# A change to a kernel

A Trainium2 kernel in raw Bass. Each change is traced through the code before it is run; then its result is given, and at the end why.

## The inputs

From the reference program:

~~~python
D_MODEL = 1024
BATCH = 1
SEQ = 512
DEPTH = 2
N_MIXERS = 4
HEAD_DIM = 64
N_HEADS = D_MODEL // HEAD_DIM
SWA_KV_HEADS = 4
SWA_WINDOW = 128
SWA_BLOCK = 128
NSA_KV_GROUPS = 2
NSA_CMP_LEN = 32
NSA_CMP_STRIDE = 16
NSA_SEL_LEN = 64
NSA_TOPK = 8
NSA_WINDOW = 512
NSA_QBLOCK = 64
NSA_FORCE_BONUS = 1.0e4
GLA_HEADS = 4
GLA_DK = D_MODEL // 2
GLA_DV = D_MODEL
GLA_GATE_RANK = 16
GLA_TAU = 16.0
GLA_CHUNK = 64
POOL_WINDOWS = (2, 4, 8, 16)
POOL_GROUP = D_MODEL // 4
MEM_LEN = 256
XATTN_HEADS = 4
FFN_DIM = 2816
DN_ALPHA = (2 * DEPTH) ** 0.25
DN_BETA = (8 * DEPTH) ** -0.25
LN_EPS = 1e-5
NEG_INF = -1e30
SWA_IN = N_HEADS * HEAD_DIM + 2 * SWA_KV_HEADS * HEAD_DIM
NSA_IN = N_HEADS * HEAD_DIM + 6 * NSA_KV_GROUPS * HEAD_DIM + 3 * N_HEADS
GLA_IN = 2 * GLA_DK + 2 * GLA_DV + GLA_GATE_RANK
kernel_name = 'hybrid_interleaved_deepnorm_macaron_block'
~~~

The reference program's inputs, by name, type and shape:

~~~text
x: float32 [1, 512, 1024]
mem: float32 [1, 256, 1024]
ln_g: float32 [2, 4, 1024]
ln_b: float32 [2, 4, 1024]
ffn1_w_gate: float32 [2, 1024, 2816]
ffn1_w_up: float32 [2, 1024, 2816]
ffn1_w_down: float32 [2, 2816, 1024]
ffn2_w_gate: float32 [2, 1024, 2816]
ffn2_w_up: float32 [2, 1024, 2816]
ffn2_w_down: float32 [2, 2816, 1024]
xattn_w_q: float32 [2, 1024, 1024]
xattn_w_kv: float32 [2, 1024, 2048]
xattn_w_o: float32 [2, 1024, 1024]
swa_w_in: float32 [1, 1024, 1536]
swa_sinks: float32 [1, 16]
swa_w_out: float32 [1, 1024, 1024]
nsa_w_in: float32 [1, 1024, 1840]
nsa_cmp_pos: float32 [1, 2, 32, 64]
nsa_cmp_w1: float32 [1, 2, 32, 64, 64]
nsa_cmp_w2: float32 [1, 2, 64, 64]
nsa_w_out: float32 [1, 1024, 1024]
gla_w_in: float32 [0, 1024, 3088]
gla_w_gate2: float32 [0, 16, 512]
gla_b_gate: float32 [0, 512]
gla_norm_g: float32 [0, 256]
gla_w_out: float32 [0, 1024, 1024]
pool_w: float32 [0, 4, 256, 256]
pool_scale: float32 [0, 1024]
~~~

## The kernel

This version passes the check below. Parts that the changes do not touch are left out, as marked.

~~~python
from contextlib import ExitStack
import numpy as np
import concourse.bass as bass
from concourse import mybir
ALU = mybir.AluOpType
ACT = mybir.ActivationFunctionType
AX = mybir.AxisListType
F32 = mybir.dt.float32
F32R = mybir.dt.float32r
I32 = mybir.dt.int32
P = 128
D = 1024
KC = D // P
SEQ = 512
NT = SEQ // P
MEM = 256
DEPTH = 2
HEADS = 16
FFN = 2816
FPARTS = (8, 7, 7)
NPAIR = sum(FPARTS)
NCMP = SEQ // 16 - 1
EPS = 1e-5
ALPHA = (2 * DEPTH) ** 0.25
MASKED = -1.0e34
# ... lines 26 to 32 stand in the diff
X_PARTS = (0, 1, 2, 4, 6, 8)
LAST = (3, 4, 5, 6, 7)
FILL = {0: ((0, 0, 1), (0, 1, 1), (0, 2, 2), (0, 4, 2), (0, 6, 1)),
        1: ((0, 7, 1), (0, 8, 2), (0, 10, 2), (0, 12, 2), (0, 14, 2)),
        2: ((1, 0, 1), (1, 1, 1), (1, 2, 1)),
        3: ((1, 3, 1), (1, 4, 1)),
        4: ((1, 5, 1), (1, 6, 1)),
        5: ((1, 8, 2), (1, 10, 2), (1, 12, 2), (1, 14, 2), (1, 7, 1))}
FILL_BEHIND = {1: (1, 3), 3: (3,), 4: (3,), 5: (1, 4)}
X_BANK = {0: (6, 4), 1: (6, 4), 4: (6, 5), 5: (6, 4)}
FILL_BANK = (5, 7)
MEMORY = {0: 1, 1: 2, 3: 3, 4: 4, 5: 5}
TOKENS = {"swa": {0: 1, 1: 2, 2: 3}, "nsa": {1: 2, 3: 3}}
OUT_BANK = (7, 6, 5)
UP_BANK = (2, 3, 4, 5)
FIRST_BANK = (2, 3, 4)
S_BANK = (4, 5, 6)
T_BANK = {"swa": (2, 3), "nsa": (2, 3, 1), "x": (2, 3)}
O_BANK = {"swa": (0,), "nsa": (0,), "x": (0, 1)}
SEEN = {"swa": ((3, 2, 1, 0),), "nsa": ((3, 2), (1, 0))}
TURNS = 6
Q_BANK = {"swa": (1, 7), "nsa": (7, 7)}
NSA_TOKENS = 2 * P + 3 * HEADS
NSA_Q = (-10, -7, -6, -4, -3, -2, -1, 1)
WITHIN = {"swa": (-1, 0, 1, 2, 4, 6), "nsa": (-10, -7, -6, -3, 7, 10, 13)}
SWA_Q = (-4, -4, -3, -2, 0, 0, 1, 2)
B_MEAN, B_RSTD, B_SHIFT, B_VAR = 0, 1, 2, 3
def head_pairs(kind):
    if kind == "swa":
        return [(i, i + 4) if e == 0 else (8 + i, 12 + i) for i in range(4) for e in range(2)]
    return [(c, c + 8) for c in range(8)]
def slope(head):
    return float(2.0 ** (-8.0 * (head + 1) / HEADS))
class Stage:
    def __init__(self, kind, layer, ln):
        self.kind, self.layer, self.ln = kind, layer, ln
        self.up, self.out, self.fill = [], [], []
# ... lines 70 to 80 left out
class Group:
    def __init__(self, count, n, pair, part, first, gate, up, base):
        self.count, self.n, self.pair, self.part, self.first = count, n, pair, part, first
        self.gate, self.up, self.base = gate, up, base
        self.i = pair - max(first, WHOLE)
# ... lines 86 to 89 left out
class Mixer:
    def __init__(self, kind):
# ... lines 92 to 96 left out
        for p in range(8):
            self.base.append(len(self.units))
            first = len(self.values)
            for br in (("swa",) if kind == "swa" else ("sel", "cmp", "win")):
# ... lines 101 to 110 left out
                for j in (3, 2, 1, 0):
                    need = n0 + 7 - 2 * j
                    whole = len(self.queries(j)) <= 2
                    for parts in ([[(0, j), (1, j)]] if whole else [[(0, j)], [(1, j)]]):
                        late = parts[0][0] if j == 0 and not whole else 0
# ... lines 116 to 120 left out
            self.values[first:] = sorted(self.values[first:], key=lambda v: v[-1].at)
# ... lines 122 to 127 left out
        self.after = [v[-1].at + behind for v in self.values]
# ... lines 129 to 175 left out
def plan():
# ... lines 177 to 181 left out
    for ln in range(NLN):
        layer, which = divmod(ln, 4)
        kind = ("ffn", ("swa", "nsa")[layer % 2], "x", "ffn")[which]
        st = Stage(kind, layer, ln)
        st.fill0 = fills
        if kind == "ffn":
            st.s0, st.g0, st.p0, st.groups = len(sizes), count, NPAIR * len([s for s in stages if s.kind == "ffn"]), []
            for part, nf in enumerate(FPARTS):
                st.up.append([(slab(), slab()) for _ in range(nf)])
                st.out.append([slab(nf) for _ in range(KC)])
                h0 = sum(FPARTS[:part])
                mine = [Group(count + p - max(h0, WHOLE), count - st.g0 + p - max(h0, WHOLE), p, part, h0,
                              *st.up[part][p - h0], st.s0 % SLOTS) for p in range(max(h0, WHOLE), h0 + nf)]
# ... lines 195 to 210 left out
def build(nc, io):
# ... lines 212 to 214 left out
    with ExitStack() as ctx:
# ... lines 216 to 220 left out
        x_hi = sb("x_hi", [P, KC, SEQ], F32R)
        x_lo = sb("x_lo", [P, KC, SEQ], F32R)
# ... lines 223 to 247 left out
        gated = [f2[:, 512 * i:512 * (i + 1)] for i in range(2)]
        hidden = [f2[:, 1024 + 512 * i:1536 + 512 * i] for i in range(2)]
# ... lines 250 to 272 left out
        comb = {1: (x_hi[:, 0:4, half[1]], x_lo[:, 0:4, half[1]]), 2: (rows4[0], rows4[1]), 3: (rows4[2], rows4[3]),
# ... lines 274 to 298 left out
        bank = [ctx.enter_context(nc.psum_tensor(f"bank{i}", [P, 512], F32)) for i in range(8)]
# ... lines 300 to 303 left out
        slab_done = sem("slab_done")
# ... lines 305 to 349 left out
        diff_ready, comb_hi, comb_lo = sem("diff_ready"), sem("comb_hi"), sem("comb_lo")
        of_pairs = {k: sem(k) for k in ("gated", "hidden", "hhi", "hlo")}
        for st in stages:
            if st.kind == "ffn":
                names = ()
            elif st.kind == "x":
                names = ("qhi", "qlo", "s", "nm", "p", "rinv", "pn", "t", "hi", "lo", "pv", "ohi", "olo")
            else:
                names = ("sink",) * (st.kind == "swa") + ("khi", "klo", "vhi", "vlo", "qhi", "qlo", "s", "add", "p", "rinv", "pn", "t", "ta", "td",
                         "pv", "ohi", "olo", "chain")
                if st.kind == "nsa":
                    names += ("stk", "stk2", "c1", "bsb", "hsum", "gelu", "c2", "chi", "clo", "gexp", "gate",
                              "zero", "post", "gated")
# ... lines 363 to 371 left out
        for st in ffns:
            for g in sum(st.groups, []):
                grouped[g.gate], grouped[g.up] = g, g
            for part in st.out:
                for j, s in enumerate(part):
                    turned_slot[s] = (st.s0 + j) % SLOTS
        def slot(s):
            return turned_slot.get(s, s % SLOTS)
        def plain(s):
            return s + 1 - len([x for x in grouped if x <= s])
        def same_slot(s):
            return max((x for x in range(s) if x not in grouped and slot(x) == slot(s)), default=None)
        def wait_lo(engine, s):
# ... lines 385 to 387 left out
            else:
                engine.wait_ge(lo_ready, plain(s) - before)
# ... lines 390 to 437 left out
        def _(sp):
            rows = {7: 0, 8: 0}
            for s, n in enumerate(sizes):
                if s >= RAW and s - RAW in grouped:
                    g = grouped[s - RAW]
                    if s - RAW == g.gate:
# ... lines 444 to 461 left out
        def _(pool):
            at = [0]
            def feed(upto):
                while at[0] <= min(upto, total - 1):
# ... lines 466 to 469 left out
                    pool.wait_ge(hi_ready, plain(s))
# ... lines 471 to 499 left out
            def base(st, j):
                pool.tensor_tensor(t[:, j, :], x_hi[:, j, :].bitcast(F32), x_lo[:, j, :].bitcast(F32),
                                   ALU.add).then_inc(base_in, 1)
            def gate_rest(g):
                pool.wait_ge(gate_hi, g.count + 1)
                hi, lo = w_gate(g)
                for i in range(2):
                    c = slice(512 * i, 512 * i + 512)
                    pool.tensor_tensor(lo[:, c], raw_half(g.gate, i), hi[:, c].bitcast(F32),
                                       ALU.subtract).then_inc(gate_lo, 1)
            def ffn(st):
                feed(st.up[0][WHOLE - 1][1])
# ... lines 512 to 524 left out
            def out_bases(st, scratch, count, load=None):
                first = st.out[0][0]
                feed(first + 2)
                pool.wait_ge(scratch, count)
                for j in range(KC):
                    base(st, j)
                    if j == 2 or j >= 4:
                        feed(first + max(j, 3))
# ... lines 533 to 538 left out
            def mixer(st):
                z, M = st.sem, mixers[st.kind]
                order = kv_order(st.kind)
                if st.kind == "nsa":
                    pool.wait_ge(slab_done, plain(st.slab[order[0]] - 1))
# ... lines 544 to 561 left out
                for n in range(M.n + 1):
# ... lines 563 to 571 left out
                    if u.br == "cmp":
                        pool.tensor_tensor(r8.rearrange("p (a b h) -> p a b h", a=2, b=2),
                                           q8.rearrange("p (a b h) -> p a b h", a=2, b=2),
                                           gates[:, :, 2 * u.p:2 * u.p + 2].rearrange("p (b a) h -> p a b h", a=2),
                                           ALU.mult).then_inc(z["gated"], 1)
                        pool.wait_ge(z["gated"], u.p + 1)
# ... lines 578 to 604 left out
            def norm(st):
                first = (st.fill[-1][2] if st.fill else st.out[-1])[-1] + 1
                for j in range(KC):
                    if j == 0:
                        feed(first + (2 if len(st.fill) < 3 else 1))
                    elif j == 1:
                        feed(first + 2)
                    elif j == 6:
                        feed(first + 3)
                    pool.wait_ge(x_full, kept(stages[st.ln + 1], j))
                    pool.tensor_tensor(x_lo[:, j, :], t[:, j, :], x_hi[:, j, :].bitcast(F32),
# ... lines 616 to 632 left out
        def _(act):
            at = [0]
            def feed(upto):
                while at[0] <= min(upto, total - 1):
# ... lines 637 to 641 left out
                    if same_slot(s) is not None:
                        act.wait_ge(slab_done, plain(same_slot(s)))
# ... lines 644 to 662 left out
            for k in range(KC):
                act.wait_ge(x_in[(0, 1, 2, 2, 3, 3, 4, 4)[k]], 16)
                act.activation(x_hi[:, k, :], t[:, k, :], ACT.Copy).then_inc(xhi_ready, 1)
                if k == 0:
                    feed(0)
            feed(1)
            act.dma_start(lng[:], io["ln_g"]).then_inc(consts_in, 16)
            act.dma_start(lnb[:], io["ln_b"]).then_inc(consts_in, 16)
            act.dma_start(sinks[:], io["sinks"]).then_inc(consts_in, 16)
            act.dma_start(cw2[:], io["cmp_w2"]).then_inc(consts_in, 16)
            def memory_in():
                act.dma_start(mem_raw, io["mem"]).then_inc(mem_in, 16)
            def memory_round(n):
                act.wait_ge(mem_in, 16 * n)
                act.activation(mem_hi, mem_raw, ACT.Copy).then_inc(mem_hi_ready, 1)
            def ffn(st):
                z = st.sem
                def gate(pair):
                    act.wait_ge(slab_done, plain(st.up[0][pair][0]))
                    if pair >= 2:
                        act.wait_ge(z["hidden"], st.p0 + pair - 1)
                    act.activation(gated[pair % 2], bank[UP_BANK[2 * pair % 4]][:], ACT.Silu).then_inc(z["gated"], 1)
                def hi(pair, first):
                    act.wait_ge(z["hidden"], st.p0 + pair + 1)
                    act.activation(h_hi[:, pair - first, :], hidden[pair % 2], ACT.Copy).then_inc(z["hhi"], 1)
                def comb_round(i, order):
                    act.wait_ge(diff_ready, 4 * ffns.index(st) + order + 1)
                    act.activation(comb[i][0], diff[i - 1], ACT.Copy).then_inc(comb_hi, 1)
                def gate_round(g):
                    landed(act, g.gate)
                    if g.i:
                        act.wait_ge(m2, g.count)
# ... lines 695 to 708 stand in the diff
                    landed(act, g.up)
                    if g.i >= 2:
                        act.wait_ge(m4, g.count - 1)
                    else:
                        act.wait_ge(slab_done, plain(st.out[g.part - 1][7] if g.part else st.s0 + 3))
                    act.activation(w_up(g)[0], raw_half(g.up, 1), ACT.Copy).then_inc(up_hi, 1)
                def keep1(g):
                    act.wait_ge(m1, g.count + 1)
                    act.activation(snaps(g, 0), bank_a(g)[:, 0:256], ACT.Copy).then_inc(snap1, 1)
                def keep2(g):
                    act.wait_ge(m6, g.count + 1)
                    act.activation(snaps(g, 1), bank_a(g)[:, 0:256], ACT.Copy).then_inc(snap2, 1)
                def keep3(g):
                    act.wait_ge(m5, g.count + 1)
                    act.activation(snaps(g, 2), bank_a(g)[:, 0:256], ACT.Copy).then_inc(snap3, 1)
                def silu_first(g):
                    act.wait_ge(first_out, g.count + 1)
                    own = gated[g.pair % 2][:, half[0]]
                    act.activation(own, own, ACT.Silu)
                def silu_second(g):
                    act.wait_ge(m3, g.count + 1)
                    act.wait_ge(z["hidden"], st.p0 + g.pair - 1)
                    act.activation(gated[g.pair % 2][:, half[1]], bank_a(g)[:, 0:256], ACT.Silu).then_inc(z["gated"], 1)
                begin = st.groups[0][0]
# ... lines 733 to 750 stand in the diff
                    for g in mine:
                        if before:
                            keep3(before)
                        keep1(g)
                        if g.next:
                            gate_round(g.next)
                        if before:
                            silu_second(before)
                        keep2(g)
                        if g.next:
                            pair_round(g.next, 0)
                            pair_round(g.next, 1)
                        else:
                            feed(st.out[part][0])
                        if before:
                            hi(before.pair, before.first)
                        silu_first(g)
                        if g.next:
                            up_round(g.next)
                        before = g
                    feed(st.out[part][1])
                    keep3(before)
                    silu_second(before)
                    feed(st.out[part][2])
                    hi(before.pair, before.first)
                    after = st.groups[part + 1][0] if part + 1 < len(FPARTS) else None
                    if not after and st.ln in MEMORY:
                        act.wait_ge(pair_lo, 2 * before.count + 2)
                        memory_in()
                    for j in range(KC):
                        feed(st.out[part][j] + 3)
                        if after and j == 5:
                            gate_round(after)
                            pair_round(after, 0)
                        elif after and j == 6:
                            pair_round(after, 1)
# ... lines 787 to 800 left out
            def norm(st):
                n0 = KC * st.ln
                done = [0]
                def fill(upto):
                    while done[0] < min(upto, len(st.fill)):
                        lay, c, ss = st.fill[done[0]]
                        act.wait_ge(slab_done, plain(ss[-1]))
# ... lines 808 to 829 left out
                for j in range(KC):
# ... lines 831 to 834 left out
                    else:
                        act.activation(x_hi[:, j, :], st.x_at(t, bank, j), ACT.Identity, bias=b).then_inc(xhi_ready, 1)
# ... lines 837 to 874 left out
            def mixer(st):
                z, M = st.sem, mixers[st.kind]
                sl = st.slab
                if st.kind == "swa":
                    feed(sl["v1"])
                    for c in range(2):
                        act.wait_ge(slab_done, plain(sl[f"ks{c}"]))
                        for half in range(2):
                            keys_round(st, 2 * c + half, bank[FIRST_BANK[c]])
                    act.wait_ge(slab_done, plain(sl["q0"]))
                    q_round(st, M, 0, bank[FIRST_BANK[2]])
                    feed(sl["q2"])
                else:
                    feed(sl["q0"] - 1)
                    for n, name in enumerate(("kc", "vc")):
                        act.wait_ge(slab_done, plain(sl[name]))
# ... lines 891 to 894 left out
                    for n, name in enumerate(("ks", "kw")):
                        act.wait_ge(slab_done, plain(sl[name]))
# ... lines 897 to 901 left out
                    act.wait_ge(slab_done, plain(sl["q0"]))
# ... lines 903 to 924 left out
                for n in range(M.end):
# ... lines 926 to 932 left out
                    if st.kind == "swa" and n == max(TOKENS["swa"]):
                        act.wait_ge(slab_done, plain(sl["v1"]))
# ... lines 935 to 939 left out
                    for p in M.q_rounded(n):
                        act.wait_ge(slab_done, plain(sl[f"q{p}"]))
# ... lines 942 to 949 left out
            def values_nsa(st, k):
# ... lines 951 to 955 left out
                else:
                    act.wait_ge(slab_done, plain(st.slab["gl"]))
# ... lines 958 to 979 left out
            def cross(st):
                z, sl = st.sem, st.slab
                def q_copy(c):
# ... lines 983 to 985 left out
                    act.wait_ge(slab_done, plain(sl[f"q{c}"]))
                    act.activation(h_hi[:, 4 + 2 * (h % 2) + f, :], b[:], ACT.Copy, scale=1 / 16).then_inc(z["qhi"], 1)
                def turned(h, j):
# ... lines 989 to 991 left out
                    act.activation(pt[:, j, :], bank[T_BANK["x"][j]][:], ACT.Copy).then_inc(z["hi"], 1)
# ... lines 993 to 1030 left out
        def _(dve):
# ... lines 1032 to 1035 left out
            def remainder(s):
                dve.wait_ge(hi_ready, plain(s))
                dve.tensor_tensor(w_lo[:, slot(s), :], w_raw[:, s % RAW, :], w_hi[:, slot(s), :].bitcast(F32),
                                  ALU.subtract).then_inc(lo_dve, 1)
            for k in range(KC):
                dve.wait_ge(xhi_ready, k + 1)
                dve.tensor_tensor(x_lo[:, k, :], t[:, k, :], x_hi[:, k, :].bitcast(F32),
# ... lines 1043 to 1045 left out
            def out_chunk(st, part, j):
# ... lines 1047 to 1055 left out
                if not last:
                    dve.wait_ge(slab_done, plain(st.out[part][j]))
# ... lines 1058 to 1066 left out
                if j == 0:
                    dve.wait_ge(slab_done, plain(st.out[part][0]))
# ... lines 1069 to 1083 left out
                dve.wait_ge(slab_done, plain(st.out[part][j]))
# ... lines 1085 to 1105 left out
            def norm(st):
# ... lines 1107 to 1127 left out
                def lo(j):
                    dve.wait_ge(xhi_ready, KC * (st.ln + 1) + j + 1)
                    dve.wait_ge(scaled, n0 + j + 1)
                    dve.scalar_tensor_tensor(out=x_lo[:, j, :], in0=st.x_at(t, bank, j), scalar=lnb[:, st.ln, j:j + 1],
                                             in1=x_hi[:, j, :].bitcast(F32), op0=ALU.add,
                                             op1=ALU.subtract).then_inc(x_ready, 1)
# ... lines 1134 to 1154 left out
                for j in range(KC):
                    scale(j)
                    if j and st is not final and not st.keeps:
                        lo(j - 1)
# ... lines 1159 to 1163 left out
                if st is not final and not st.keeps:
                    lo(KC - 1)
                fill(len(st.fill))
            def ffn(st):
                z = st.sem
                def hid(pair, up, scalar):
                    if pair >= 2:
                        dve.wait_ge(z["hhi"], st.p0 + pair - 1)
                        dve.wait_ge(z["hlo"], st.p0 + pair - 1)
                    dve.wait_ge(z["gated"], st.p0 + pair + 1)
                    dve.scalar_tensor_tensor(out=hidden[pair % 2], in0=gated[pair % 2], scalar=scalar, in1=up, op0=ALU.mult,
                                             op1=ALU.mult).then_inc(z["hidden"], 1)
                def whole(pair):
                    dve.wait_ge(slab_done, plain(st.up[0][pair][1]))
                    hid(pair, bank[UP_BANK[(2 * pair + 1) % 4]][:], 0.5)
                def lo(pair, first):
                    dve.wait_ge(z["hhi"], st.p0 + pair + 1)
                    dve.tensor_tensor(h_lo[:, pair - first, :], hidden[pair % 2], h_hi[:, pair - first, :].bitcast(F32),
                                      ALU.subtract).then_inc(z["hlo"], 1)
                d0 = 4 * ffns.index(st)
                def differences(which):
                    k1, k2 = t[:, 0:4, :], t[:, 4:8, :]
                    if which == 1:
                        dve.tensor_tensor(diff[0], k1[:, :, half[0]], k1[:, :, half[1]], ALU.subtract).then_inc(diff_ready, 1)
                    elif which == 2:
                        dve.wait_ge(diff_ready, d0 + 1)
                        dve.scalar_tensor_tensor(out=diff[1], in0=diff[0], scalar=-1.0, in1=k2[:, :, half[1]], op0=ALU.mult,
                                                 op1=ALU.subtract).then_inc(diff_ready, 1)
                    elif which == 3:
                        dve.tensor_tensor(diff[2], k2[:, :, half[1]], k1[:, :, half[1]], ALU.subtract).then_inc(diff_ready, 1)
                    else:
                        dve.wait_ge(diff_ready, d0 + 2)
                        dve.scalar_tensor_tensor(out=diff[3], in0=diff[1], scalar=-1.0, in1=k2[:, :, half[0]], op0=ALU.mult,
                                                 op1=ALU.subtract).then_inc(diff_ready, 1)
                def comb_rest(i, order):
                    dve.wait_ge(comb_hi, d0 + order + 1)
                    dve.tensor_tensor(comb[i][1], diff[i - 1], comb[i][0].bitcast(F32), ALU.subtract).then_inc(comb_lo, 1)
                def sums_first(g):
                    landed(dve, g.up)
                    if g.count:
                        dve.wait_ge(pair_lo, 2 * g.count)
                    dve.tensor_tensor(wsum[:, 1024:1536], raw_half(g.up, 0), raw_half(g.up, 1), ALU.add).then_inc(wsum_ready, 1)
                    landed(dve, g.gate)
                    dve.tensor_tensor(wsum[:, 512:1024], raw_half(g.gate, 0), raw_half(g.up, 0),
                                      ALU.add).then_inc(wsum_ready, 1)
                def sums_second(g):
                    dve.wait_ge(wsum_ready, 4 * g.count + 1)
                    dve.tensor_tensor(wsum[:, 0:512], wsum[:, 1024:1536], raw_half(g.gate, 0), ALU.add).then_inc(wsum_ready, 1)
                    dve.wait_ge(wsum_ready, 4 * g.count + 3)
                    dve.tensor_tensor(wsum[:, 1536:2048], wsum[:, 0:512], raw_half(g.gate, 1), ALU.add).then_inc(wsum_ready, 1)
                def pair_rest(g, second):
                    hi, rest = w_pair(g, second)
                    dve.wait_ge(pair_hi, 2 * g.count + 1 + second)
                    dve.tensor_tensor(rest, wsum[:, 1024 * second:1024 * second + 1024], hi.bitcast(F32),
                                      ALU.subtract).then_inc(pair_lo, 1)
                def up_rest(g):
                    hi, rest = w_up(g)
                    dve.wait_ge(up_hi, g.count + 1)
                    dve.tensor_tensor(rest, raw_half(g.up, 1), hi.bitcast(F32), ALU.subtract).then_inc(up_lo, 1)
                def first(g):
                    dve.wait_ge(snap1, g.count + 1)
                    dve.wait_ge(m2, g.count + 1)
                    dve.tensor_tensor(gated[g.pair % 2][:, half[0]], snaps(g, 0), bank_b(g)[:, half[1]],
                                      ALU.add).then_inc(first_out, 1)
                def up2(g):
                    dve.wait_ge(snap3, g.count + 1)
                    dve.wait_ge(m7, g.count + 1)
                    dve.tensor_tensor(bank_b(g)[:, half[1]], snaps(g, 2), bank_b(g)[:, half[0]], ALU.add).then_inc(up2_out, 1)
                def up1(g):
                    dve.wait_ge(snap2, g.count + 1)
                    dve.wait_ge(m4, g.count + 1)
                    dve.tensor_tensor(bank_b(g)[:, half[0]], snaps(g, 1), bank_b(g)[:, half[0]], ALU.add).then_inc(up1_out, 1)
                    dve.wait_ge(up1_out, g.count + 1)
                    hid(g.pair, bank_b(g)[:], -0.5)
                begin = st.groups[0][0]
                if st.ln:
                    dve.wait_ge(x_full, kept(st, KC - 1))
                differences(1)
# ... lines 1242 to 1262 stand in the diff
                    for g in mine:
                        if before:
                            up2(before)
                        if g.next:
                            sums_first(g.next)
                        if g is not begin:
                            first(g)
                        if g.next:
                            sums_second(g.next)
                            pair_rest(g.next, 0)
                        if before:
                            up1(before)
                        if g.next:
                            pair_rest(g.next, 1)
                        if before:
                            lo(before.pair, before.first)
                        if g.next:
                            up_rest(g.next)
                        before = g
                    up2(before)
                    up1(before)
                    lo(before.pair, before.first)
                    after = st.groups[part + 1][0] if part + 1 < len(FPARTS) else None
                    for j in range(KC):
                        out_chunk(st, part, j)
                        if after and j == 4:
                            sums_first(after)
                            sums_second(after)
                        elif after and j in (5, 6):
                            pair_rest(after, j - 5)
                    if after:
# ... lines 1294 to 1310 left out
            def mixer(st):
# ... lines 1312 to 1345 left out
                def gate(k):
                    g = gates[:, NT - 1 - k, :]
                    dve.wait_ge(z["gexp"], k + 1)
                    link(dve.tensor_scalar(g, g, 1.0, None, ALU.add))
                    dve.reciprocal(g, g).then_inc(z["gate"], 1)
                    dve.wait_ge(z["gate"], k + 1)
                if st.kind == "nsa":
                    gate(0)
                    gate(1)
# ... lines 1355 to 1369 left out
                def biased(u):
# ... lines 1371 to 1394 left out
                    if st.kind == "swa":
                        bias, first = dist[:, 896 - w:896], nsinks[:, 2 * u.p + u.half:2 * u.p + u.half + 1]
# ... lines 1397 to 1399 left out
                    else:
                        bias, first, dst = dist[:, 512 - w:512], 3.0e38, dst[:, 0:w]
                    dve.tensor_tensor_reduce(dst, src[:, 0:w], bias, -slope(h), first, ALU.add, ALU.min,
                                             negm[:, c:c + 1]).then_inc(z["add"], 1)
                for n in range(M.end):
                    if n < M.n:
                        biased(M.units[n])
                    if st.kind == "nsa" and n - 3 in TOKENS["nsa"]:
                        gate(TOKENS["nsa"][n - 3])
# ... lines 1409 to 1417 left out
                    if st.kind == "swa" and n == max(TOKENS["swa"]):
                        dve.wait_ge(slab_done, plain(st.slab["v1"]))
# ... lines 1420 to 1430 left out
            def cross(st):
# ... lines 1432 to 1441 left out
                for h in range(4):
# ... lines 1443 to 1452 left out
                    for j in range(2):
                        dve.wait_ge(z["hi"], 2 * h + j + 1)
                        dve.tensor_tensor(pt[:, 2 + j, :], bank[T_BANK["x"][j]][:], pt[:, j, :].bitcast(F32),
                                          ALU.subtract).then_inc(z["lo"], 1)
# ... lines 1457 to 1473 left out
        def _(pe):
            def chunk(s, dst, m_hi, m_lo, k, n, moving=SEQ):
# ... lines 1476 to 1481 left out
                if k == n - 1:
                    last.then_inc(slab_done, 1)
            def product(s, dst, m_hi, m_lo, n):
                for k in range(n):
                    chunk(s, dst, m_hi, m_lo, k, n)
            def together(st, group):
                group = [(s, dst, 2 * (n == 2)) for n, (s, dst) in enumerate(group)]
                for k in range(KC):
                    w = slice(k * P, (k + 1) * P)
                    pe.wait_ge(xhi_ready, KC * st.ln + k + 1)
                    for s, dst, behind in group:
                        if k == 0:
                            pe.wait_ge(hi_ready, plain(s))
                        pe.matmul(dst, w_hi[:, slot(s), w], x_hi[:, k, :], start=k == 0, stop=False)
                    if k == KC - 1:
                        break
                    for s, dst, behind in group:
# ... lines 1499 to 1501 left out
                        if m >= 0:
                            pe.matmul(dst, w_lo[:, slot(s), m * P:(m + 1) * P], x_hi[:, m, :], start=False, stop=False)
                    pe.wait_ge(x_ready, KC * st.ln + k + 1)
                    for s, dst, behind in group:
                        pe.matmul(dst, w_hi[:, slot(s), w], x_lo[:, k, :], start=False, stop=False)
                for s, dst, behind in group:
                    for m in range(KC - 1 - behind, KC):
                        pe.matmul(dst, w_lo[:, slot(s), m * P:(m + 1) * P], x_hi[:, m, :], start=False, stop=False)
                    pe.wait_ge(x_ready, KC * (st.ln + 1))
                    pe.matmul(dst, w_hi[:, slot(s), (KC - 1) * P:KC * P], x_lo[:, KC - 1, :], start=False,
                              stop=True).then_inc(slab_done, 1)
            def alone(st, s, dst):
                pe.wait_ge(hi_ready, plain(s))
                for k in range(KC):
                    pe.wait_ge(xhi_ready, KC * st.ln + k + 1)
                    pe.matmul(dst, w_hi[:, slot(s), k * P:(k + 1) * P], x_hi[:, k, :], start=k == 0, stop=False)
                wait_lo(pe, s)
                for k in range(KC):
                    pe.matmul(dst, w_lo[:, slot(s), k * P:(k + 1) * P], x_hi[:, k, :], start=False, stop=False)
                for k in range(KC):
                    pe.wait_ge(x_ready, KC * st.ln + k + 1)
                    last = pe.matmul(dst, w_hi[:, slot(s), k * P:(k + 1) * P], x_lo[:, k, :], start=False,
                                     stop=k == KC - 1)
                last.then_inc(slab_done, 1)
            def first_slab(s, dst):
                pe.wait_ge(pool_set, 5)
                warm(10)
                pe.wait_ge(hi_ready, plain(s))
                for k in range(KC + 2):
                    if k < KC:
                        pe.wait_ge(xhi_ready, k + 1)
                        pe.matmul(dst, w_hi[:, slot(s), k * P:(k + 1) * P], x_hi[:, k, :], start=k == 0, stop=False)
                    if 1 <= k <= KC:
                        pe.wait_ge(x_ready, k)
                        pe.matmul(dst, w_hi[:, slot(s), (k - 1) * P:k * P], x_lo[:, k - 1, :], start=False, stop=False)
                    if k == 2:
                        wait_lo(pe, s)
                    if k >= 2:
                        last = pe.matmul(dst, w_lo[:, slot(s), (k - 2) * P:(k - 1) * P], x_hi[:, k - 2, :], start=False,
                                         stop=k == KC + 1)
                last.then_inc(slab_done, 1)
            def by_pass(s, dst):
                pe.wait_ge(hi_ready, plain(s))
                for k in range(KC):
                    pe.matmul(dst, w_hi[:, slot(s), k * P:(k + 1) * P], x_hi[:, k, :], start=k == 0, stop=False)
                for k in range(KC):
                    pe.matmul(dst, w_hi[:, slot(s), k * P:(k + 1) * P], x_lo[:, k, :], start=False, stop=False)
                wait_lo(pe, s)
                for k in range(KC):
                    last = pe.matmul(dst, w_lo[:, slot(s), k * P:(k + 1) * P], x_hi[:, k, :], start=False,
                                     stop=k == KC - 1)
                last.then_inc(slab_done, 1)
            def token_major(ss, b, i, src_hi, src_lo, width):
# ... lines 1555 to 1557 left out
                for k in range(KC):
                    if width == NSA_TOKENS:
                        w = slice(k * width, (k + 1) * width)
                        hi, lo = [m[:, a:a + len(ss), :].rearrange("p s d -> p (s d)")[:, w] for m in (w_hi, w_lo)]
                        dst = b
                    else:
                        w = slice(k * P, (k + 1) * P)
                        hi, lo = w_hi[:, a:a + len(ss), w], w_lo[:, a:a + len(ss), w]
                        dst = b.rearrange("p (s d) -> p s d", d=P)
                    pe.matmul(dst, src_hi[:, k, rows], hi, start=k == 0, stop=False)
                    pe.matmul(dst, src_lo[:, k, rows], hi, start=False, stop=False)
                    last = pe.matmul(dst, src_hi[:, k, rows], lo, start=False, stop=k == KC - 1)
                return last
            def out_slab(st, part, j, chunks):
# ... lines 1572 to 1575 left out
                for k in chunks:
# ... lines 1577 to 1585 left out
                    if j == 0 or (st.kind != "ffn" and j < 3):
                        pe.wait_ge(z["hlo"] if st.kind == "ffn" else z["olo"], (st.p0 if st.kind == "ffn" else 0) + h0 + k + 1)
                    chunk(s, bank[OUT_BANK[j % 3]][:], h_hi, h_lo, k, n)
            def fill_slabs(st, m, chunks=range(KC)):
# ... lines 1590 to 1608 left out
                if KC - 1 in chunks:
                    last.then_inc(slab_done, 2)
# ... lines 1611 to 1647 left out
                for m in range(2, len(st.fill)):
                    fill_slabs(st, m)
            def shift(st):
                pe.wait_ge(pool_set, 6)
                pe.wait_ge(out_free, out_reads(st, len(st.out) - 1, 0))
                pe.matmul(bank[B_SHIFT][:], ones8[:], t[:, 0, :], start=True, stop=True).then_inc(shift_ready, 1)
            def out(st, part, begun):
                n = FPARTS[part] if st.kind == "ffn" else KC
                for j in range(KC):
                    out_slab(st, part, j, range(begun.get(j, 0), n))
                    if j == 1 and part == len(st.out) - 1:
                        shift(st)
            def quarter(dst, w, i, moving, begin, done):
                hi, lo = w
                m_hi, m_lo = moving
                for k in range(4):
                    c = slice(512 * i + P * k, 512 * i + P * k + P)
                    pe.matmul(dst, hi[:, c], m_hi[:, k, :], start=begin and k == 0, stop=False, skip_group_check=True)
                    pe.matmul(dst, hi[:, c], m_lo[:, k, :], start=False, stop=False, skip_group_check=True)
                    last = pe.matmul(dst, lo[:, c], m_hi[:, k, :], start=False, stop=k == 3, skip_group_check=True)
                last.then_inc(done, 1)
            def x_block(rows, cols):
                k = slice(4 * rows, 4 * rows + 4)
                return x_hi[:, k, half[cols]], x_lo[:, k, half[cols]]
            def ffn(st):
                z = st.sem
                c0 = 4 * ffns.index(st)
                def prod1(g):
                    if g.n == 1:
                        pe.wait_ge(z["hidden"], st.p0 + WHOLE)
                    else:
                        pe.wait_ge(z["gated"], st.p0 + max(g.pair - 1, WHOLE))
# ... lines 1680 to 1686 stand in the diff
                    pe.wait_ge(snap3, g.count + 1)
                    pe.wait_ge(pair_lo, 2 * g.count + 2)
# ... lines 1689 to 1701 stand in the diff
                def prod6(g):
                    if g.n == 0:
                        pe.wait_ge(comb_lo, c0 + 1)
                    pe.wait_ge(snap1, g.count + 1)
                    pe.wait_ge(pair_lo, 2 * g.count + 1)
                    quarter(bank_a(g)[:, 0:256], w_pair(g, 0), 0, comb[2], False, m6)
                def prod7(g):
                    if g.n == 0:
                        pe.wait_ge(comb_lo, c0 + 2)
                    pe.wait_ge(first_out, g.count + 1)
                    quarter(bank_b(g)[:, half[0]], w_pair(g, 0), 1, comb[3], False, m7)
                group = [(st.up[0][0][0], bank[2][:]), (st.up[0][0][1], bank[3][:]), (st.up[0][1][0], bank[4][:])]
                if st.ln:
                    together(st, group)
                else:
                    first_slab(*group[0])
                    by_pass(*group[1])
# ... lines 1719 to 1728 stand in the diff
                        prod1(g)
                        prod2(g)
                        if before:
                            prod3(before)
                        prod6(g)
                        if before:
                            prod4(before)
                        prod7(g)
                        prod5(g)
                        before = g
                    out_slab(st, part, 0, range(0, 3))
                    prod3(before)
                    out_slab(st, part, 0, range(3, 5))
                    prod4(before)
                    out_slab(st, part, 0, range(5, nf - 1))
                    out_slab(st, part, 1, range(0, 3))
                    out(st, part, {0: nf - 1, 1: 3})
            def fill_banks(st):
                if st.ln:
                    before = stages[st.ln - 1]
                    if before.fill:
                        pe.wait_ge(fill_lo, before.fill0 + len(before.fill))
            def q_chunk(st, M, p, k):
                if k == 0:
                    if st.kind == "nsa":
                        pe.wait_ge(st.sem["qlo"], 2 * p)
                    elif p > 2:
                        pe.wait_ge(st.sem["qlo"], 2 * p - 2)
                    if p == 1 and st.kind == "nsa":
                        pe.wait_ge(st.sem["gexp"], 1)
                    elif p == 2 and st.kind == "swa":
                        pe.wait_ge(st.sem["vlo"], 1)
                chunk(st.slab[f"q{p}"], bank[M.q_bank(p)][:], x_hi, x_lo, k, KC)
# ... lines 1762 to 1809 left out
            def values(st, M, v):
# ... lines 1811 to 1822 left out
                begin, end = v == M.first_value(p), v == M.last_value(p)
                ring = len(O_BANK[st.kind])
                if begin and p >= ring:
                    pe.wait_ge(z["olo"], p - ring + 1)
                elif begin and p == 0 and st.kind == "swa":
                    pe.wait_ge(z["vhi"], 1)
                    pe.wait_ge(z["vlo"], 1)
                elif begin and p == 0:
# ... lines 1831 to 1840 left out
                for n, (half, j, probs) in enumerate(parts):
                    rows, i0 = slice(64 * half, 64 * half + 64), M.queries(j)[0]
                    o = dst[rows, P * i0:P * (i0 + len(M.queries(j)))]
                    last = pe.matmul(o, vals[:, b, j, rows], probs, start=begin and n < 2, stop=end and n >= len(parts) - 2,
                                     skip_group_check=True)
                last.then_inc(z["pv"], 1)
            def mixer(st):
                z, M, sl = st.sem, mixers[st.kind], st.slab
                if st.kind == "swa":
                    alone(st, sl["ks0"], bank[2][:])
                    product(sl["ks1"], bank[3][:], x_hi, x_lo, KC)
                    product(sl["q0"], bank[4][:], x_hi, x_lo, KC)
# ... lines 1853 to 1855 left out
                else:
                    together(st, [(sl["kc"], bank[2][:]), (sl["vc"], bank[3][:]), (sl["ks"], bank[4][:])])
                    fill_banks(st)
                    product(sl["kw"], bank[5][:], x_hi, x_lo, KC)
                    product(sl["q0"], bank[6][:], x_hi, x_lo, KC)
# ... lines 1861 to 1910 left out
            def tokens(st, k):
                sl = st.slab
                if st.kind == "swa":
                    last = token_major([sl["v0"], sl["v1"]], bank[k // 2][:, 256 * (k % 2):256 * (k % 2) + 256], k, x_hi, x_lo,
                                       256)
                    if k == NT - 1:
                        last.then_inc(slab_done, 2)
                    return
                last = token_major([sl["vs"], sl["vw"], sl["gl"]], bank[(7, 0, 1, 2)[k]][:, 0:NSA_TOKENS], NT - 1 - k, x_hi,
                                   x_lo, NSA_TOKENS)
                if k == NT - 1:
                    last.then_inc(slab_done, 3)
# ... lines 1923 to 1928 left out
            def cross(st):
                z, sl = st.sem, st.slab
                alone(st, sl["q0"], bank[2][:])
                product(sl["q1"], bank[3][:], x_hi, x_lo, KC)
                product(sl["q2"], bank[4][:], x_hi, x_lo, KC)
                fill_banks(st)
                def q(c):
                    if c >= 5:
                        pe.wait_ge(z["qlo"], c - 1)
                    product(sl[f"q{c}"], bank[(7, 6)[c % 2]][:], x_hi, x_lo, KC)
# ... lines 1939 to 1954 left out
                def turn_x(h, j):
                    pe.wait_ge(z["pn"], 4 * h + 4)
                    if h:
                        pe.wait_ge(z["lo"], 2 * h - 1 + j)
# ... lines 1959 to 1964 left out
                def values_x(h, f):
# ... lines 1966 to 1968 left out
                    for j in range(2):
                        pe.wait_ge(z["lo"], 2 * h + j + 1)
# ... lines 1971 to 2014 left out
def lay_out(a):
    w8, w7 = [], []
    mem_slabs = [slabs(w) for w in a["xattn_w_kv"]]
    def ffn(i, gate, up, down):
        g, u = slabs(a[gate][i]), slabs(a[up][i])
# ... lines 2020 to 2025 left out
    def mixer(kind):
        w_in, w_out = a[kind + "_w_in"][0], a[kind + "_w_out"][0]
        heads = [h for pair in head_pairs(kind) for h in pair]
# ... lines 2029 to 2059 left out
    swa_heads = [h for pair in head_pairs("swa") for h in pair]
# ... lines 2061 to 2064 left out
    after = np.concatenate([pos[:, :, 1:], np.zeros_like(pos[:, :, :1])], 2)
# ... lines 2066 to 2088 left out
~~~

## The check

Each version is built for the chip and then run in the instruction-level simulator with its race detector on. The run must end, and the outputs must be finite and agree with the reference within bounds. A version can fail by a data race, a semaphore race, a deadlock, NaN or inf, wrong values, a read of memory that it has not written, or a refusal by the build. The simulator fills memory that was never written with NaN and refuses most reads of bytes that still belong to an earlier tile.

## Change 1, to the kernel above

~~~diff
--- before.py
+++ after.py
@@ -26,7 +26,7 @@
 EMPTY = -1.0e29
 SLOTS = 4
 RAW = 3
-WHOLE = 3
+WHOLE = 2
 SLAB = KC * P
 NLN = 4 * DEPTH
 KEEPS = (2, 3, 6)
@@ -695,14 +695,14 @@
                     elif g.part:
                         act.wait_ge(slab_done, plain(st.out[g.part - 1][4]))
                     else:
-                        act.wait_ge(slab_done, plain(st.s0 + 4))
+                        act.wait_ge(slab_done, plain(st.s0))
                     act.activation(w_gate(g)[0], raw(g.gate), ACT.Copy).then_inc(gate_hi, 1)
                 def pair_round(g, second):
                     act.wait_ge(wsum_ready, 4 * g.count + 3 + second)
                     if g.i >= 2:
                         act.wait_ge((m7, m3)[second], g.count - 1)
                     elif g.i == 1:
-                        act.wait_ge(slab_done, plain(st.out[g.part - 1][6] if g.part else st.s0 + 5))
+                        act.wait_ge(slab_done, plain(st.out[g.part - 1][6] if g.part else st.s0 + 2))
                     act.activation(w_pair(g, second)[0], wsum[:, 1024 * second:1024 * second + 1024],
                                    ACT.Copy).then_inc(pair_hi, 1)
                 def up_round(g):
@@ -733,18 +733,16 @@
                 feed(st.up[0][WHOLE - 1][1])
                 gate(0)
                 comb_round(2, 1)
+                gate_round(begin)
                 hi(0, 0)
                 gate(1)
+                pair_round(begin, 0)
                 comb_round(3, 2)
+                pair_round(begin, 1)
                 hi(1, 0)
+                act.wait_ge(slab_done, plain(st.s0 + 3))
+                comb_round(1, 0)
                 comb_round(4, 3)
-                pair_round(begin, 0)
-                gate_round(begin)
-                gate(2)
-                pair_round(begin, 1)
-                hi(2, 0)
-                act.wait_ge(slab_done, plain(st.s0 + 5))
-                comb_round(1, 0)
                 up_round(begin)
                 for part, mine in enumerate(st.groups):
                     before = None
@@ -1242,21 +1240,19 @@
                 differences(2)
                 differences(3)
                 whole(0)
+                comb_rest(2, 0)
                 lo(0, 0)
-                comb_rest(2, 0)
+                sums_first(begin)
+                sums_second(begin)
+                pair_rest(begin, 0)
                 differences(4)
                 whole(1)
+                comb_rest(3, 1)
+                pair_rest(begin, 1)
+                first(begin)
                 lo(1, 0)
-                comb_rest(3, 1)
-                sums_first(begin)
-                sums_second(begin)
-                comb_rest(4, 2)
-                whole(2)
-                pair_rest(begin, 0)
-                pair_rest(begin, 1)
-                lo(2, 0)
-                first(begin)
-                comb_rest(1, 3)
+                comb_rest(1, 2)
+                comb_rest(4, 3)
                 up_rest(begin)
                 for part, mine in enumerate(st.groups):
                     before = None
@@ -1680,7 +1676,7 @@
                     pe.wait_ge(gate_lo, 2 * g.count + 1)
                     quarter(bank_a(g)[:, 0:256], w_gate(g), 0, x_block(0, 0), True, m1)
                 def prod2(g):
-                    pe.wait_ge(z["hidden"], st.p0 + max(g.pair - 1, 2))
+                    pe.wait_ge(z["hidden"], st.p0 + max(g.pair - 1, WHOLE - 1))
                     pe.wait_ge(gate_lo, 2 * g.count + 2)
                     quarter(bank_b(g)[:, half[1]], w_gate(g), 1, x_block(1, 0), True, m2)
                 def prod3(g):
@@ -1689,13 +1685,13 @@
                     quarter(bank_a(g)[:, 0:256], w_pair(g, 1), 1, x_block(1, 1), False, m3)
                 def prod4(g):
                     if g.n == 0:
-                        pe.wait_ge(comb_lo, c0 + 3)
+                        pe.wait_ge(comb_lo, c0 + 4)
                     pe.wait_ge(up_lo, g.count + 1)
                     pe.wait_ge(up2_out, g.count + 1)
                     quarter(bank_b(g)[:, half[0]], w_up(g), 0, comb[4], False, m4)
                 def prod5(g):
                     if g.n == 0:
-                        pe.wait_ge(comb_lo, c0 + 4)
+                        pe.wait_ge(comb_lo, c0 + 3)
                     pe.wait_ge(snap2, g.count + 1)
                     pe.wait_ge(pair_lo, 2 * g.count + 2)
                     quarter(bank_a(g)[:, 0:256], w_pair(g, 1), 0, comb[1], False, m5)
@@ -1719,10 +1715,6 @@
                     by_pass(*group[2])
                 fill_banks(st)
                 product(st.up[0][1][1], bank[5][:], x_hi, x_lo, KC)
-                pe.wait_ge(z["gated"], st.p0 + 1)
-                product(st.up[0][2][0], bank[2][:], x_hi, x_lo, KC)
-                pe.wait_ge(z["hidden"], st.p0 + 1)
-                product(st.up[0][2][1], bank[3][:], x_hi, x_lo, KC)
                 for part, nf in enumerate(FPARTS):
                     before = None
                     for g in st.groups[part]:
~~~

### Trace

1. The hunks in order.
   - `WHOLE` goes from 3 to 2, which moves pair 2 (slabs s0+4, s0+5) into `grouped` and sets its `Group.i` to 0.
   - `gate_round` waits for slab s0 instead of s0+4, and `pair_round` at i==1 for s0+2 instead of s0+5 (`slab_done`, `w_hi` slots).
   - The ACT prologue loses `gate(2)`, `hi(2, 0)`. It moves `gate_round`, both `pair_round` calls and comb 1 and 4, and waits for s0+3.
   - The DVE prologue loses `whole(2)`, `lo(2, 0)`. It moves the sums, `pair_rest`, `first(begin)` and the comb remainders, and swaps their last two.
   - `prod2` takes `max(g.pair - 1, WHOLE - 1)` on "hidden".
   - `prod4` and `prod5` swap their `comb_lo` thresholds.
   - PE loses two whole products into banks 2 and 3.

2. Numbering. Whole slabs are now s0 to s0+3. The first group is pair 2, with gate s0+4 and up s0+5. `plain(s)` subtracts grouped slabs, so a wait on `plain(s0+4)` would now count only through s0+3. The printed `plain` waits written with `st.s0` name s0, s0+2 and s0+3, all ungrouped. `up_round` already used s0+3. Part 0 has six groups, pairs 2 to 7. The line advancing `count` is left out.

3. Are the weight slots free when groups overwrite them? The ring has `SLOTS = 4`, so s0 to s0+3 occupy base to base+3 once each. The old gate wait s0+4, with `out[4]` in later parts, points at slot base; its only whole-slab user is now s0, and s0 is waited for. The old i==1 wait s0+5, with `out[6]`, covers base+1 and base+2; now s0+2 covers both, because PE finishes slabs in issue order. `up_round` and s0+3 match base+3. This is inference, since the definitions of `w_gate`, `w_pair` and `w_up` are left out.

4. What protects `pair_round` at i==0, which has no slab wait? The passing code ran its first call in part 0 knowing only s0+3, and in later parts knowing only `out[4]`. Those sets free no common slot, so that pair appears to live outside the ring. The new call stands after `gate(1)`, which waits for s0+2. The ring therefore gives no fault here.

5. Does the comb order agree on three engines? `differences` raises `diff_ready` in order 1, 2, 3, 4. ACT runs `comb_round(2, 1)`, `(3, 2)`, `(1, 0)`, `(4, 3)`, so `comb_hi` reaches 1 to 4 for combs 2, 3, 1, 4. DVE runs `comb_rest(2, 0)`, `(3, 1)`, `(1, 2)`, `(4, 3)`, waiting for 1, 2, 3, 4. On PE, `prod6` waits for 1 (comb 2), `prod7` for 2 (comb 3), `prod5` for 3 (comb 1) and `prod4` for 4 (comb 4). All four match.

6. Comb 1 overwrites `x_hi[:, 0:4, half[1]]` and the same part of `x_lo`. Could a product still read it? The last whole product is now s0+3, into bank 5, and ACT waits for `plain(st.s0 + 3)` first; DVE's remainder follows through `comb_hi`. The group products use `x_block(0, 0)`, `(1, 0)` and `(1, 1)`, none of which is rows 0:4, half 1. Closed.

7. Does DVE block at `first(begin)`? It needs `snap1` 1 and `m2` 1 (counts for the first stage). `keep1` follows `up_round(begin)` on ACT. Before it ACT needs hidden p0+2 for `hi(1, 0)`, from `whole(1)`, already issued, and `diff_ready` 4, from `differences(4)`, also earlier. `pair_round(begin, 1)` needs `wsum_ready` 4, again earlier. `m1` needs gated p0+2 and `gate_lo`; `m2` needs hidden p0+1. The first half comes from `gate(1)` and `whole(0)`. `gate_rest` follows `gate_hi`; its call in Pool is left out.

8. The remaining first trip: `prod6` needs `pair_lo` 1 and `comb_lo` 1, both issued before `first(begin)`. `prod7` needs `comb_lo` 2 and `first_out`. `prod5` needs `snap2`, `pair_lo` 2 and `comb_lo` 3, the latter after `first`. `sums_first(g.next)` needs raw s0+7, whose buffer (`RAW = 3`) held s0+4; that gate has been read by the sums and by the gate rounding. No cycle appears.

9. PSUM. Whole reads now are: bank 2 by `gate(0)`, bank 3 by `whole(0)`, bank 4 by `gate(1)`, bank 5 by `whole(1)`. At n==0 `prod1` waits for gated p0+2. That also implies hidden p0+1, since `gate(1)` follows `hi(0, 0)` on ACT, whose queue the Trainium skill calls strict FIFO. Banks 2, 3 and 4 are therefore free.

10. Could `prod2` write bank 5 too early? It waits for hidden p0+max(1, 1) = p0+1, and `whole(1)` raises p0+2. If `bank_b` at n==0 were bank 5, PE would write it beside a DVE read, a collision in the Trainium skill's PSUM page. `bank_b` is left out. The old n==1 wait of hidden `WHOLE` before `prod1` fits `bank_a` alternating 2 and 3; it does not say where `bank_b` starts. A pair-parity scheme would give bank 3, which is free. With `bank_b` starting at bank 4 or under pair parity the wait suffices; the printed lines do not convict.

11. A middle trip, pair 3 (n==1): `prod1` waits for hidden p0+2 and `prod2` for hidden p0+max(2, 1) = p0+2. All four whole reads are then over. For pair 7, `prod1` waits for gated p0+6 and `prod2` for hidden p0+6, the reads of pair 5. Closed.

12. SBUF ping-pong. Pair 2 uses `gated[0]`. `first(begin)` writes it after `whole(0)`'s read, held by `first`'s own chain: `m2` requires hidden p0+1, which is `whole(0)`'s completion. `silu_second` waits for hidden p0+1. `hid` for pair 2 waits for hhi and hlo p0+1 before reusing `hidden[0]`. `lo(1, 0)` after `first` reads `hidden[1]`, untouched. `h_hi` indices 0 and 1, then 2, stay in order.

13. Moved sums: `wsum` and the pair remainder are now written before `differences(4)` and `comb_rest(3, 1)` read `diff`. An alias of `diff[1]` or `diff[2]` with them would corrupt values. The passing code already read `diff[0]` after both writes and `diff[3]` after the sums. The allocation is left out, so nothing printed shows an alias.

14. Weighing: the slab waits, comb counts and engine orders agree after renumbering, and no cycle was found. The riskiest new access is `prod2` into `bank_b` for pair 2, held by `pe.wait_ge(z["hidden"], st.p0 + max(g.pair - 1, WHOLE - 1))` together with gated p0+2 in `prod1`. The remaining exposure is a bank race if `bank_b` starts at bank 5. The forecast is a pass.

Verdict before the run: it passes the check (chance of passing: 68 in 100).

### Result

The version passed the check. It also gave the right result on a Trainium2 chip.

## Why change 1 passed

A near version deadlocked:

~~~text
DeadlockException: Deadlock detected!
simulate(): machine quiescent with 18 timeline(s) still parked — deadlock:
  core 0 I-1028: parked on SemWait { wait: SyncWait { sync_type: semaphore, id: 156, ant_name: Some("gate_hi"), wait_mode: sem_ge_imm, wait_value: Some(2), wait_reg: None }, receive_overhead_ns: 35 }
  core 0 I-11946: parked on SemWait { wait: SyncWait { sync_type: semaphore, id: 163, ant_name: Some("snap1"), wait_mode: sem_ge_imm, wait_value: Some(1), wait_reg: None }, receive_overhead_ns: 12 }
[cut]
~~~

From that version to this one:

~~~diff
--- before.py
+++ after.py
@@ -1246,9 +1246,9 @@
                 sums_second(begin)
                 pair_rest(begin, 0)
+                differences(4)
                 whole(1)
                 comb_rest(3, 1)
                 pair_rest(begin, 1)
                 first(begin)
-                differences(4)
                 lo(1, 0)
                 comb_rest(1, 2)
~~~

The order is easiest to break on DVE, where `first(begin)` blocks on `snap1`. That increment comes from `keep1`. ACT reaches `keep1` only after `comb_round(4, 3)`, which waits for `diff_ready` d0 + 4, and `up_round(begin)`. The fourth `diff_ready` increment is `differences(4)`, on DVE's own queue. Each queue runs in program order, so `differences(4)` must precede `first(begin)`. Here it stands before `whole(1)`, and the cycle cannot form. This rule comes from the code, with the Trainium skill's strict FIFO for VectorE and ScalarE.

The near version put `differences(4)` behind `first(begin)`. DVE then waits for `snap1`, while ACT waits in `comb_round(4, 3)` for an increment that DVE has not reached. The message's I-11946, parked on `snap1` at 1, is either that `first(begin)` or PE's first `prod6`, which waits for the same count; both stand behind the same stop. I-1028, parked on `gate_hi` at 2, is likely Pool's `gate_rest` for the second group, whose `gate_round` stands behind the same stop. The entry for ACT's `diff_ready` wait is cut, so that link is read from the code.

The other moved waits also meet: `comb_lo` thresholds 3 and 4 are swapped together with `comb_rest(1, 2)` and `comb_rest(4, 3)`, and the slab waits name s0, s0+2 and s0+3, of which s0+2 also counts s0+1, so they cover the users of the four slots.

The trace in hindsight. Step 7 decided it: it found `diff_ready` 4 supplied by `differences(4)` ahead of `first(begin)`, exactly the link the near version cut. Steps 5 and 8 rightly matched the remaining comb and pair counts. Step 14 ranked `prod2` into `bank_b` as the riskiest place, whereas the near run shows the DVE order to be the tight one. Steps 3, 4, 10 and 13 rested on the left-out definitions of the weight views, `bank_b` and the aliases of `diff`. The passing run settles that the simulator found no race or wrong value there, and the chip run gave the right result.

To carry over. When a prologue shared by two in-order engines is reordered, check for each blocking wait that every increment the other engine needs before answering it is issued ahead of that wait.
